# Gated recurrence and short-convolution mixer, layer norms, grouped top-2 expert layer

A Trainium2 kernel in raw Bass, and a series of changes to it. Each change is traced through the code, then its result is given.

The sync engine streams input and output weights through two `raw` buffers; the scalar and vector engines split each chunk into high and low parts, and the tensor engine adds three products per pair. Gated recurrence and short convolution give `y`, which is split the same way, projected, added to the residual and normalised. The router picks two experts per token, and one-hot matmuls in `sum_rows` build tables of gather and scatter rows for blocks of 64 tokens. Experts then run as items through a ring of weight slots and pairs of PSUM banks, first unrolled, then in a `Fori`, then unrolled again, then as overflow items. Counting semaphores order all engines, and `wait_free` holds a writer until the bank or buffer used two items back, or one back for overflow items, has been read.

## The inputs

The reference program's inputs, by name, type and shape:

~~~text
x: float32 [1, 512, 1024]
w_in: float32 [1024, 2560]
rg_conv_w: float32 [4, 512]
rg_conv_b: float32 [512]
rg_gate_a_w: float32 [8, 64, 64]
rg_gate_a_b: float32 [512]
rg_gate_x_w: float32 [8, 64, 64]
rg_gate_x_b: float32 [512]
rg_lambda: float32 [512]
sc_conv_w: float32 [3, 512]
w_out: float32 [1024, 1024]
ln1_g: float32 [1024]
ln1_b: float32 [1024]
router_group_w: float32 [1024, 4]
router_group_b: float32 [4]
router_expert_w: float32 [1024, 32]
router_expert_b: float32 [32]
exp_w_gate: float32 [32, 1024, 256]
exp_w_up: float32 [32, 1024, 256]
exp_w_down: float32 [32, 256, 1024]
ln2_g: float32 [1024]
ln2_b: float32 [1024]
~~~

## The kernel

This version passes the check below. Parts that the changes do not touch are left out, as marked.

~~~python
from contextlib import ExitStack
import concourse.bass as bass
from concourse import mybir
F32 = mybir.dt.float32
F32R = mybir.dt.float32r
BF16 = mybir.dt.bfloat16
F16 = mybir.dt.float16
U32 = mybir.dt.uint32
I32 = mybir.dt.int32
ALU = mybir.AluOpType
ACT = mybir.ActivationFunctionType
AX = mybir.AxisListType.X
P = 128
BLOCK = 64
RING = 6
FIRST = RING + 1
TOP_K = 2
RG_C = 8.0
LN_EPS = 1e-5
ALPHA = 2.0 ** 0.25
FAR = 1e30
RNE = 12582912.0
NO_ROW = 4096.0
WARM_UP_START = 20
WARM_UP_COUNTS = 30
WARM_UP_FIRST = 8
WARM_UP_EXPERTS = 4
LOG_TERMS = 9
# ... lines 29 to 32 left out
):
    _, T, D = x.shape
    RG_TAPS, D_RG = rg_conv_w.shape
    SC_TAPS, D_SC = sc_conv_w.shape
    N_GROUPS = router_group_w.shape[1]
    N_EXP, _, F = exp_w_gate.shape
    PER_GROUP = N_EXP // N_GROUPS
    NR = N_GROUPS + N_EXP
    TT = T // P
    KT = D // P
    CT = D_RG // P
    H = D // 2
    CHUNK = 2048
    WCOLS = CHUNK // KT
    N_IN = 5 * D_RG // WCOLS
    N_OUT = D * D // P // CHUNK
    N_CHUNKS = N_IN + N_OUT
    HL = 3
    PER_BLOCK = D_RG // WCOLS
    MAX_OVER = TOP_K * T // BLOCK
    ITEMS = N_EXP + MAX_OVER
    assert T == 512 and D == 1024 and D_RG == D_SC == 512 and F == 256 and N_OUT == 4
    PARAMS = RG_TAPS + 4 + SC_TAPS
    P_RGW, P_RGB, P_AB, P_XB, P_LAM, P_SCW = 0, RG_TAPS, RG_TAPS + 1, RG_TAPS + 2, RG_TAPS + 3, RG_TAPS + 4
    with ExitStack() as ctx:
        base = -(-nc.sbuf_base // 64) * 64
        place = [base]
        def at(name, shape, dt, offset):
            return nc.alloc_sbuf_tensor_at(name, shape, dt, offset=offset)
# ... lines 62 to 137 left out
        SLOT = 24576
# ... lines 139 to 148 left out
        PAD = RG_TAPS - 1
# ... lines 150 to 163 left out
        chan += 3 * 2048
        assert chan <= ring + 3 * SLOT
        w_hi = [at(f"w_hi{b}", [P, CHUNK], F32R, ring + (3 + b) * SLOT) for b in range(HL)]
        w_lo = [at(f"w_lo{b}", [P, CHUNK], F32R, ring + (3 + b) * SLOT + 8192) for b in range(HL)]
        w_hi = [w_hi[c % HL] for c in range(N_CHUNKS - 1)] + [at("w_hi_last", [P, CHUNK], F32R, spare + 8192 * (N_CHUNKS % 2))]
        w_lo = [w_lo[c % HL] for c in range(N_CHUNKS - 1)] + [at("w_lo_last", [P, CHUNK], F32R, spare + 8192 * (1 - N_CHUNKS % 2))]
        Y3 = 3
        y_first = at("y_first", [P, Y3, SLOT // 4], F32R, ring + 3 * SLOT)
        y_rest = at("y_rest", [P, 2 * KT * P], F32R, shared_y)
        y_base = ring + 5 * SLOT + 16384
        def y_cols(lo, k, skip):
            c = skip + (lo * KT + k) * P
            return slice(c, c + P)
        def y_tiles(lo, k):
            return y_first[:, :, y_cols(lo, k, 4096)], y_rest[:, y_cols(lo, k, 0)]
        def y_tile(lo, k, t):
            return y_first[:, t, y_cols(lo, k, 4096)] if t < Y3 else y_rest[:, y_cols(lo, k, 0)]
        def by_tiles(src):
            return src[:, 0:Y3 * P].rearrange("p (t n) -> p t n", t=Y3), src[:, Y3 * P:]
        par_rows = at("par_rows", [PARAMS, D_RG], F32, shared)
        iota_i = at("iota_i", [P, 120], I32, y_base + 4096)
        tanh3 = at("tanh3", [P, T], F32, y_base + 2048)
        wga = at("wga", [P, CT, 64], F32, shared_y + 4096)
        wgx = at("wgx", [P, CT, 64], F32, shared_y + 6144)
        th = [tanhs[:, j, :] for j in range(3)] + [tanh3[:, :]]
        h1 = at("h1", [P, TT, D], F32, ring + SLOT)
        ln2g = at("ln2g", [P, D], F32, ring + SLOT + 16384)
        ln2b = at("ln2b", [P, D], F32, ring + SLOT + 20480)
        pair_y = [[at(f"pair_y{k}_{t}", [P, D], F32, ring + 2 * SLOT + 4096 * (TOP_K * t + k)) for k in range(TOP_K)] for t in range(TT)]
        diag = at("diag", [P, 1 + TOP_K * TT, P], F32, ring + 3 * SLOT + 8192)
        xg = [at(f"xg{b}", [P, H], F32, spare + 2048 * b) for b in range(RING)]
        ys += [at(f"ys{b}", [P, H], F32, spare + 2048 * (RING + b - 4)) for b in range(4, RING)]
        NP = TOP_K * TT
# ... lines 197 to 212 left out
        DVE_ADDED = 1
        def z_of(t, h):
            return pair_y[t][1][:, h * H:(h + 1) * H] if t < DVE_ADDED else psum[2 * t + h][:, :]
        h1_rows = nc.dram_tensor("h1_rows", (2 * T, H), F32, kind="Internal").ap()
        y_pairs = nc.dram_tensor("y_pairs", (2 * TOP_K * T, H), F32, kind="Internal").ap()
        psum = [ctx.enter_context(nc.psum_tensor(f"bank{b}", [P, 512], F32)) for b in range(8)]
        def sem(name):
            return ctx.enter_context(nc.semaphore(name))
# ... lines 221 to 317 left out
        BLOCK_ORDER = (0, 1, 3, 4, 2)
        def w_in_chunk(c):
            col = BLOCK_ORDER[c // PER_BLOCK] * D_RG + c % PER_BLOCK * WCOLS
            return w_in[:, col:col + WCOLS].rearrange("(k p) n -> p k n", p=P)
        def w_out_chunk(c):
            h, kh = divmod(c - N_IN, 2)
            return w_out[kh * 512:(kh + 1) * 512, h * 512:(h + 1) * 512].rearrange("(k p) n -> p k n", p=P)
        def chunks_used(eng, n):
            if n <= N_IN:
                eng.wait_ge(projected, 2 * n)
            elif n == N_IN + 1:
                eng.wait_ge(out_half, 1)
            else:
                eng.wait_ge(mixed, TT)
        def static(i):
            return isinstance(i, int)
        def gu_of(w, e):
            w = w[e:e + 1] if static(e) else w[bass.ds(e, 1)]
            return w.rearrange("a (h p j) f -> p (a h) (j f)", h=2, p=P)
        def dn_of(e):
            w = exp_w_down[e:e + 1] if static(e) else exp_w_down[bass.ds(e, 1)]
            return w.rearrange("a (p j) d -> p (a j d)", p=P)
        def gu_place(s, which):
            return wgu[s][:, which, :, :].rearrange("p (h j) f -> p h (j f)", h=2)
        def slot_of(q):
            return q if q < FIRST else (q - 1) % RING
        def loads_of(q, r):
            return r + (1 if q < FIRST else (q - 1) // RING + 1)
        def rounds(engine, body):
            head, turns = FIRST + 1, (N_EXP - 1 - (FIRST + 1)) // RING
            for q in range(head):
                body(q, 0)
            with engine.Fori(0, turns) as r:
                for u in range(RING):
                    body(head + u, r)
            for q in range(head + turns * RING, N_EXP):
                body(q, 0)
        def overflow(engine, body):
            n = engine.value_load(n_over[0:1, 0:1], min_val=0, max_val=MAX_OVER)
            with engine.If(n > 0):
                with engine.Fori(0, n) as j:
                    body(j)
        def before(q, r):
            return r * 16 + 16 * (q // RING) if not static(r) else 16 * (r + q // RING)
        def mains(b):
            return 16 * len(range(b, N_EXP, RING))
        def gathered(q, r):
            return before(q, r) + (0 if q % RING == 0 else 16)
        def wait_free(eng, done, i, lag):
            if not static(i) or i >= lag:
                eng.wait_ge(done, i + 1 - lag)
        block = ctx.enter_context(nc.Block())
        @block.sync
        def _(sp_):
            def load_x(h):
                sp_.dma_start(xres[:, :, h * H:(h + 1) * H], x_rows_dram[:, h * H:(h + 1) * H].rearrange("(t p) d -> p t d", p=P)).then_inc(x_in[h], 16)
            def load_first(h):
                ks = slice(h * KT // 2, (h + 1) * KT // 2)
                sp_.dma_start(raw[0][:, :].rearrange("p (k n) -> p k n", k=KT)[:, ks, :], w_in_chunk(0)[:, ks, :]).then_inc(raw_first[h], 16)
            for h in range(2):
                load_x(h)
                load_first(h)
            for c in range(1, N_CHUNKS):
                if c >= 2:
                    sp_.wait_ge(w_hi_ready, c - 1)
                    sp_.wait_ge(w_lo_ready, c - 1)
                k = KT if c < N_IN else KT // 2
                sp_.dma_start(raw[c % 2][:, :].rearrange("p (k n) -> p k n", k=k),
                              w_in_chunk(c) if c < N_IN else w_out_chunk(c)).then_inc(raw_in[c % 2], 16)
            def load_gu(e, s, done):
                sp_.dma_start(gu_place(s, 0), gu_of(exp_w_gate, e)).then_inc(done, 16)
                sp_.dma_start(gu_place(s, 1), gu_of(exp_w_up, e)).then_inc(done, 16)
            def load_dn(e, s, done):
                sp_.dma_start(wdn[s][:, :, :].rearrange("p j d -> p (j d)"), dn_of(e)).then_inc(done, 16)
            chunks_used(sp_, N_IN)
            load_gu(0, 0, gu_in[0])
            load_dn(0, 0, dn_in[0])
            sp_.wait_ge(y_lo_ready, KT)
            for s in range(1, 3):
                load_gu(s, s, gu_in[s])
                load_dn(s, s, dn_in[s])
            first, second = (3 + c % HL for c in (N_IN, N_IN + 1))
            last, = {3, 4, 5} - {first, second}
            chunks_used(sp_, N_IN + 1)
            load_gu(first, first, gu_in[first])
            chunks_used(sp_, N_IN + 2)
            load_gu(second, second, gu_in[second])
            for t in range(Y3):
                sp_.wait_ge(mixed, TT + t + 1)
                load_dn(3 + t, 3 + t, dn_in[3 + t])
            sp_.wait_ge(mixed, 2 * TT)
            load_gu(last, last, gu_in[last])
            sp_.wait_ge(h1_ready, 2 * TT)
            load_dn(RING, RING, dn_in[RING])
            sp_.wait_ge(h1_stored, 16 * TT)
            sp_.wait_ge(first_summed, 2)
            load_gu(RING, RING, gu_in[RING])
            def refill(q, r):
                i = q + r * RING
                done = i - RING + (0 if static(r) and q < FIRST + RING else 1)
                s = slot_of(q)
                sp_.wait_ge(gu_summed, done)
                load_gu(i, s, gu_in[s])
                sp_.wait_ge(dn_summed, done)
                load_dn(i, s, dn_in[s])
# ... lines 423 to 433 left out
            def load_over(j):
                e = sp_.value_load(over_exp_i[0:1, bass.ds(j, 1)], min_val=0, max_val=N_EXP - 1)
                sp_.wait_ge(dn_summed, j + N_EXP)
                load_gu(e, 0, gu_in[0])
                load_dn(e, 0, dn_in[0])
# ... lines 439 to 447 left out
            for t in range(TT):
                for k in range(TOP_K):
                    src = y_pairs[2 * (k * T + t * P):2 * (k * T + (t + 1) * P), :]
                    sp_.dma_start(pair_y[t][k][:, :], src.rearrange("(p a) h -> p (a h)", a=2)).then_inc(pairs_in[t][k], 16)
            for t in range(TT - 1):
                sp_.wait_ge(out_ready_pool, t + 1)
# ... lines 454 to 460 left out
        @block.gpsimd
        def _(pool):
            pool.memset(ident[:, :], 0.0).then_inc(ident_done, 1)
            pool.wait_ge(ident_done, 1)
            pool.affine_select(out=ident[:, :], in_=ident[:, :], compare_op=ALU.not_equal, fill=1.0,
                               base=0, pattern=[[-1, P]], channel_multiplier=1).then_inc(ident_done, 1)
            pool.memset(tri[:, :], 1.0).then_inc(const_pool, 1)
            pool.memset(ones[:, :], 1.0).then_inc(const_pool, 1)
            pool.iota(iota_i[:, 0:N_GROUPS], pattern=[[-1, N_GROUPS]], base=N_GROUPS, channel_multiplier=0).then_inc(const_pool, 1)
            pool.iota(iota_i[:, 4:4 + N_EXP], pattern=[[-1, N_EXP]], base=N_EXP, channel_multiplier=0).then_inc(const_pool, 1)
            pool.iota(iota_i[:, 36:36 + BLOCK], pattern=[[1, BLOCK]], base=0, channel_multiplier=0).then_inc(const_pool, 1)
            for k in range(TOP_K):
                pool.iota(iota_i[:, 100 + TT * k:100 + TT * (k + 1)], pattern=[[2 * P, TT]], base=-int(NO_ROW), channel_multiplier=2).then_inc(const_pool, 1)
            pool.iota(iota_i[:, 108:116], pattern=[[2 * P, TOP_K * TT]], base=-int(NO_ROW), channel_multiplier=2).then_inc(const_pool, 1)
            pool.memset(iota_i[:, 116:120], int(NO_ROW)).then_inc(const_pool, 1)
            pool.wait_ge(const_pool, 9)
            pool.affine_select(out=tri[:, :], in_=tri[:, :], compare_op=ALU.is_gt, fill=0.0,
                               base=0, pattern=[[1, P]], channel_multiplier=-1).then_inc(const_pool, 1)
            pool.wait_ge(const_pool, 10)
            pool.memset(iota_i[64:128, 116:117], int(NO_ROW) + 1).then_inc(const_pool, 1)
            pool.wait_ge(const_pool, 11)
            pool.memset(zeros[:, :], 0.0).then_inc(const_pool, 1)
            pool.memset(held[:, :], 1.0).then_inc(pool_chain, 1)
            pool.wait_ge(const_pool, 12)
            pool.tensor_copy(iota_f[:, :], iota_i[:, :]).then_inc(const_done, 1)
            for j in range(CT):
                pool.memset(rg_pad[j][:, 0:PAD], 0.0).then_inc(pads_zero, 1)
            pool.wait_ge(raw_first[1], 16)
            for w, dst in ((rg_gate_a_w, wga), (rg_gate_x_w, wgx)):
                pool.dma_start(dst[:, :, :], w.rearrange("(a b) i j -> (b i) a j", b=2)).then_inc(gates_in, 16)
            pool.dma_start(ln_g[:, :], row(ln1_g).to_broadcast([P, D])).then_inc(ln1_in, 16)
            pool.dma_start(ln_b[:, :], row(ln1_b).to_broadcast([P, D])).then_inc(ln1_in, 16)
# ... lines 493 to 499 left out
            for t in range(TT):
                if t == TT - 1:
                    pool.wait_ge(mixed, 2 * TT)
                    for b in range(1, RING):
                        pool.memset(xg[b][:, :], 0.0).then_inc(xg_zero, 1)
                pool.wait_ge(h1_ready, 2 * t + 2)
                pool.dma_start(h1_rows[2 * t * P:2 * (t + 1) * P, :].rearrange("(p a) h -> p (a h)", a=2), xres[:, t, :]).then_inc(h1_stored, 16)
            pool.wait_ge(routed, TT)
            for b in range(2):
                pool.memset(hid[b][:, :], 0.0).then_inc(hid_zero, 1)
            pool.wait_ge(xg_zero, RING - 1)
            pool.wait_ge(h1_stored, 16 * TT)
            pool.wait_ge(rows_ready, 1)
            def gather(b, rows):
                pool.indirect_dma_start(out=xg[b][:, :], out_offset=None, in_=h1_rows,
                                        in_offset=bass.IndirectOffsetOnAxis(ap=rows, axis=0),
                                        bounds_check=2 * T - 1, oob_is_err=False).then_inc(x_gathered[b], 16)
            def scatter(b, rows):
                pool.indirect_dma_start(out=y_pairs, out_offset=bass.IndirectOffsetOnAxis(ap=rows, axis=0),
                                        in_=ys[b][:, :], in_offset=None,
                                        bounds_check=2 * TOP_K * T - 1, oob_is_err=False).then_inc(y_scattered[b], 16)
            for i in range(1, RING):
                gather(i, x_rows[:, i:i + 1])
            SCATTER_LAG = 2
# ... lines 524 to 559 left out
        def _(act):
            for n, v in enumerate((rg_conv_w, row(rg_conv_b), row(rg_gate_a_b), row(rg_gate_x_b), row(rg_lambda), sc_conv_w)):
                at_row = (P_RGW, P_RGB, P_AB, P_XB, P_LAM, P_SCW)[n]
                act.dma_start(par_rows[at_row:at_row + v.shape[0], :], v).then_inc(params_in, 16)
            def first_cols(t, h):
                return t[:, h * CHUNK // 2:(h + 1) * CHUNK // 2]
            def split_hi_first(h):
                act.wait_ge(raw_first[h], 16)
                act.activation(first_cols(w_hi[0], h), first_cols(raw[0], h), ACT.Copy).then_inc((w_hi_first, w_hi_ready)[h], 1)
            def split_hi(c):
                act.wait_ge(raw_in[c % 2], 16 * (c // 2 + c % 2))
                if c == N_CHUNKS - 1:
                    act.wait_ge(w_lo_ready, c)
                elif c >= HL:
                    chunks_used(act, c - HL + 1)
                act.activation(w_hi[c][:, :], raw[c % 2][:, :], ACT.Copy).then_inc(w_hi_ready, 1)
            for k in range(KT):
                if k == KT // 2:
                    split_hi_first(1)
                act.wait_ge(x_turned, k + 1)
                act.activation(xT_hi[:, k, :], psum[k][:, :], ACT.Copy).then_inc(xT_hi_ready, 1)
                if k == 0:
                    split_hi_first(0)
            def evacuate(c, func, dst):
                for n in range(2):
                    act.wait_ge(projected, 2 * c + n + 1)
                    act.activation(dst[2 * (c % 2) + n], psum[(2 * c + n) % 4][:, :], func).then_inc(act_evacuated, 1)
            def y_split_hi(k, src):
                act.wait_ge(y_ready, k + 1)
                dst, parts = y_tiles(0, k), by_tiles(src)
                act.activation(dst[0], parts[0], ACT.Copy)
                act.activation(dst[1], parts[1], ACT.Copy).then_inc(y_hi_ready, 1)
            split_hi(1)
            act.wait_ge(par_ready, 1)
            act.activation(sp[:, 0, :], par[:, :, P_LAM], ACT.Abs).then_inc(lam_abs, 1)
            act.wait_ge(lam_abs, 1)
            act.activation(sp[:, 1, :], sp[:, 0, :], ACT.Exp, scale=-1.0).then_inc(lam_exp, 1)
            pad_dst = [t[:, PAD:PAD + T] for t in rg_pad]
# ... lines 598 to 630 left out
            def copy_h1T(t):
                for n in range(2):
                    act.wait_ge(h1_turned, 2 * t + n + 1)
                    if t >= 2:
                        act.wait_ge(logits_summed, t - 1)
                    act.activation(h1T[t % 2][:, 4 * n:4 * n + 4, :], psum[4 + 2 * (t % 2) + n][:, :], ACT.Copy).then_inc(h1T_ready, 1)
# ... lines 637 to 645 left out
            def gate(i, b, lag):
                act.wait_ge(gu_summed, i + 1)
                wait_free(act, hid_ready, i, lag)
                act.activation(gated[b][:, :], psum[2 + b][0:BLOCK, 0:F], ACT.Silu).then_inc(gated_ready, 1)
            def copy_y(i, b, yb, scattered):
                act.wait_ge(dn_summed, i + 1)
                if not static(scattered) or scattered > 0:
                    act.wait_ge(y_scattered[yb], scattered)
                act.activation(ys[yb][:, :], psum[6 + b][:, :], ACT.Copy).then_inc(y_copied, 1)
            def copy_main_y(q, r):
                copy_y(q + r * RING, q % 2, q % RING, before(q, r))
            def act_item(q, r):
                if q == N_EXP - 1:
                    copy_main_y(q - 1, r)
                gate(q + r * RING, q % 2, 2)
                if 1 <= q < N_EXP - 1:
                    copy_main_y(q - 1, r)
            rounds(act, act_item)
            copy_main_y(N_EXP - 1, 0)
            def act_over(j):
                gate(j + N_EXP, 0, 1)
                copy_y(j + N_EXP, 0, 0, 16 * j + mains(0))
# ... lines 668 to 681 left out
        def _(pe):
            def keep_busy(bank, n):
                for _ in range(n):
                    pe.transpose(bank[:, 0:P], ident[:, :], ident[:, :])
            pe.wait_ge(ident_done, 2)
            keep_busy(psum[7], WARM_UP_START)
            def turn_x_columns(h):
                pe.wait_ge(x_in[h], 16)
                for k in range(h * KT // 2, (h + 1) * KT // 2):
                    for t in range(TT):
                        mm = pe.transpose(psum[k][:, t * P:(t + 1) * P], xres[:, t, k * P:(k + 1) * P], ident[:, :])
                    mm.then_inc(x_turned, 1)
            turn_x_columns(0)
            def products(dst, a_hi, a_lo, b_hi, b_lo, start, stop):
                pe.matmul(dst, a_hi, b_hi, start=start, stop=False)
                pe.matmul(dst, a_hi, b_lo, start=False, stop=False)
                return pe.matmul(dst, a_lo, b_hi, start=False, stop=stop)
            for c in range(N_IN):
# ... lines 700 to 735 left out
                if c in (3, 4):
                    pe.wait_ge(gates_in, 32)
                    for j in range(2 * c - 6, 2 * c - 4):
                        pe.wait_ge(xc_ready, j + 1)
# ... lines 740 to 745 left out
                        mm.then_inc(gates_summed, 1)
            def out_products(c, t, first, last):
                hi, lo = (w[c][:, :].rearrange("p (k n) -> p k n", k=4) for w in (w_hi, w_lo))
                kh = (c - N_IN) % 2
                bank = psum[(4 if c - N_IN < 2 else 0) + t]
                for k in range(4):
                    mm = products(bank[:, :], y_tile(0, 4 * kh + k, t), y_tile(1, 4 * kh + k, t), hi[:, k, :], lo[:, k, :],
                                  first and k == 0, last and k == 3)
                return mm
            for c in (N_IN, N_IN + 1):
                pe.wait_ge(w_hi_ready, c + 1)
                pe.wait_ge(w_lo_ready, c + 1)
                kh = (c - N_IN) % 2
                pe.wait_ge(y_hi_ready, CT * (kh + 1))
                pe.wait_ge(y_lo_ready, CT * (kh + 1))
                for t in range(TT):
                    mm = out_products(c, t, kh == 0, kh == 1)
                    if kh == 1:
                        mm.then_inc(mixed, 1)
                    elif t == TT - 1:
                        mm.then_inc(out_half, 1)
# ... lines 767 to 769 left out
            def turn_h1(t):
                if t >= 2:
                    pe.wait_ge(h1T_ready, 2 * (t - 1))
                for n in range(2):
                    pe.wait_ge(h1_ready, 2 * t + n + 1)
                    for k in range(4):
                        mm = pe.transpose(psum[4 + 2 * (t % 2) + n][:, k * P:(k + 1) * P], xres[:, t, (4 * n + k) * P:(4 * n + k + 1) * P], ident[:, :])
                    mm.then_inc(h1_turned, 1)
            def router(t):
                if t == 0:
# ... lines 780 to 786 left out
            for t in range(TT):
                out_products(N_IN + 2, t, True, False)
                out_products(N_IN + 3, t, False, True).then_inc(mixed, 1)
                if t >= 2:
                    turn_h1(t - 2)
# ... lines 792 to 802 left out
                for q in range(min(t, TT)):
                    mm = pe.matmul(dst, ones[:, :], chosen_b[:, q, :], start=q == 0, stop=t == TT and q == TT - 1)
                if t < TT:
                    mm = pe.matmul(dst, tri[:, :], chosen_b[:, t, :], start=t == 0, stop=True)
            mm.then_inc(counted, 1)
            keep_busy(psum[7], WARM_UP_FIRST)
            def sum_rows(bank, slots, hots):
                for n in range(NP):
                    for half in range(2):
                        mm = pe.matmul(psum[bank][half * BLOCK:(half + 1) * BLOCK, 0:hots.shape[2]], slots[:, n, :], hots[:, n, :],
                                       start=n == 0, stop=n == NP - 1)
                return mm
            def take_first(n):
                cols = slice(n * F, (n + 1) * F)
                for t in range(TT):
                    for h in range(2):
                        mm = pe.matmul(psum[4 + n][h * BLOCK:(h + 1) * BLOCK, 0:F], hot_first[:, t, :],
                                       xres[:, t, h * H:(h + 1) * H][:, cols], start=t == 0, stop=t == TT - 1)
                mm.then_inc(first_summed, 1)
            pe.wait_ge(first_hot, TT)
            take_first(0)
            take_first(1)
            pe.wait_ge(hot_ready, 2)
            sum_rows(1, hot_slot, hot_x).then_inc(table_summed, 1)
            pe.wait_ge(hot_ready, 3)
            sum_rows(6, hot_slot, hot_y).then_inc(table_summed, 1)
            def turn_x(i, b, g, lag, filled, count):
                pe.wait_ge(filled, count)
                wait_free(pe, xTg_ready, i, lag)
                for j in range(4):
                    rows = xg[g][:, :].rearrange("p (m j) -> p j m", j=4)[:, j, :]
                    mm = pe.transpose(psum[b][:, j * P:(j + 1) * P], rows, ident[:, :])
                mm.then_inc(xg_turned, 1)
            def gate_up(i, s, b, lag, loads):
                pe.wait_ge(gu_in[s], 32 * loads)
                pe.wait_ge(xTg_ready, i + 1)
                wait_free(pe, hid_ready, i, lag)
                for k in range(KT):
                    h, j = divmod(k, 4)
                    for which in range(2):
                        mm = pe.matmul(psum[2 + b][BLOCK * which:BLOCK * which + BLOCK, 0:F],
                                       xTg[b][:, j, h * BLOCK:(h + 1) * BLOCK], wgu[s][:, which, k, :],
                                       start=k == 0, stop=k == KT - 1)
                mm.then_inc(gu_summed, 1)
            def turn_hid(i, b, lag):
                pe.wait_ge(hid_ready, i + 1)
                wait_free(pe, hidT_ready, i, lag)
                for j in range(2):
                    cols = hid[b][:, :].rearrange("p (m j) -> p j m", j=2)[:, j, :]
                    mm = pe.transpose(psum[4 + b][:, j * P:(j + 1) * P], cols, ident[:, :])
                mm.then_inc(hid_turned, 1)
            def down(i, s, b, lag, loads):
                pe.wait_ge(dn_in[s], 16 * loads)
                pe.wait_ge(hidT_ready, i + 1)
                wait_free(pe, y_copied, i, lag)
                for j in range(2):
                    for n in range(2):
# ... lines 860 to 862 left out
            def turn_main_x(q, r):
                turn_x(q + r * RING, q % 2, q % RING, 2, x_gathered[q % RING], gathered(q, r))
            def main_down(q, r):
                down(q + r * RING, slot_of(q), q % 2, 2, loads_of(q, r))
            def pe_item(q, r):
                if q > 0 and (not static(r) or q + 1 < N_EXP):
                    turn_main_x(q + 1, r)
                if q == N_EXP - 1:
                    main_down(q - 1, r)
                gate_up(q + r * RING, slot_of(q), q % 2, 2, loads_of(q, r))
                if q == 0:
                    turn_main_x(1, 0)
                    pe.wait_ge(over_hot_ready, 2)
                    sum_rows(3, over_slot, over_x_hot).then_inc(over_summed, 1)
                    sum_rows(7, over_slot, over_y_hot).then_inc(over_summed, 1)
                if 1 <= q < N_EXP - 1:
                    main_down(q - 1, r)
                turn_hid(q + r * RING, q % 2, 2)
            keep_busy(psum[7], WARM_UP_EXPERTS)
            turn_x(0, 0, 0, 2, first_copied, 2)
            rounds(pe, pe_item)
            main_down(N_EXP - 1, 0)
            def pe_over(j):
                i, loads = j + N_EXP, j + 1 + sum(slot_of(q) == 0 for q in range(N_EXP))
                turn_x(i, 0, 0, 1, x_gathered[0], 16 * j + mains(0))
                gate_up(i, 0, 0, 1, loads)
                turn_hid(i, 0, 1)
                down(i, 0, 0, 1, loads)
# ... lines 891 to 909 left out
        def _(dve_):
            v = dve_
            chain = [0]
            def link(ins):
                chain[0] += 1
                ins.then_inc(dve, 1)
                v.wait_ge(dve, chain[0])
            def split_lo(c):
                v.wait_ge(w_hi_ready, c + 1)
                v.tensor_tensor(w_lo[c][:, :], raw[c % 2][:, :], w_hi[c][:, :], ALU.subtract).then_inc(w_lo_ready, 1)
            def step(ins):
                chain[0] += 1
                ins.then_inc(dve, 1)
            def before_last():
                v.wait_ge(dve, chain[0] - 1)
            def split_lo_first(h):
                cols = slice(h * CHUNK // 2, (h + 1) * CHUNK // 2)
                v.wait_ge((w_hi_first, w_hi_ready)[h], 1)
                v.tensor_tensor(w_lo[0][:, cols], raw[0][:, cols], w_hi[0][:, cols], ALU.subtract).then_inc((w_lo_first, w_lo_ready)[h], 1)
# ... lines 929 to 952 left out
            link(v.tensor_scalar(nc8[:, :], tmp, RG_C, None, ALU.mult))
            v.tensor_scalar(c8[:, :], tmp, -RG_C, None, ALU.mult).then_inc(c8_ready, 1)
            def taps(dst, src, j, first, n, bias, done=None):
                w = lambda i: par[:, j, first + i:first + i + 1]
                if bias is None:
# ... lines 958 to 966 left out
            def rg_conv(j):
                v.wait_ge(act_evacuated, j + 1)
                v.wait_ge(pads_zero, j + 1)
                taps(conv[j][:, 0:T], lambda i: rg_pad[j][:, i:i + T], j, P_RGW, RG_TAPS, par[:, j, P_RGB:P_RGB + 1], xc_ready)
            def drive(j):
                a, u, m = gr[j][:, :], gi[j][:, :], conv[j][:, 0:T]
                v.wait_ge(decay_in, j + 1)
                link(v.tensor_tensor(u, u, m, ALU.mult))
                link(v.tensor_tensor(m, a, a, ALU.mult))
                v.scalar_tensor_tensor(out=m, in0=m, scalar=1.0, in1=th[j], op0=ALU.add, op1=ALU.mult).then_inc(drive_sq, 1)
            def recurrence(j):
                a, u, m = gr[j][:, :], gi[j][:, :], conv[j][:, 0:T]
                v.wait_ge(drive_root, j + 1)
                link(v.tensor_tensor(u, u, m, ALU.mult))
                link(v.tensor_tensor_scan(m, a, u, 0.0, ALU.mult, ALU.add))
                v.tensor_tensor(th[j], m, gelu_g[:, j, :], ALU.mult).then_inc(y_ready, 1)
# ... lines 983 to 988 left out
                taps(sc_conv[j][:, :], lambda i: sc_pad[j][:, i:i + T], j, P_SCW, SC_TAPS, None)
            def y_short(j):
                v.wait_ge(projected, 16 + j + 1)
                v.tensor_tensor(y_sc[j][:, :], psum[j % 4][:, :], sc_conv[j][:, :], ALU.mult).then_inc(y_ready, 1)
            def y_split_lo(k, src):
                v.wait_ge(y_hi_ready, k + 1)
                hi, dst, parts = y_tiles(0, k), y_tiles(1, k), by_tiles(src)
                v.tensor_tensor(dst[0], parts[0], hi[0], ALU.subtract)
                v.tensor_tensor(dst[1], parts[1], hi[1], ALU.subtract).then_inc(y_lo_ready, 1)
            for s in range(N_CHUNKS - 2):
                split_lo(s + 2)
                if s in (1, 2):
                    rg_conv(2 * s - 2)
                    rg_conv(2 * s - 1)
                if s == 5:
# ... lines 1004 to 1020 left out
            def residual(n):
                h, t = divmod(n, TT)
                part = xres[:, t, h * H:(h + 1) * H]
                v.wait_ge(mixed, n + 1)
                link(v.scalar_tensor_tensor(out=part, in0=part, scalar=ALPHA, in1=psum[(4, 0)[h] + t][:, :], op0=ALU.mult, op1=ALU.add))
                link(v.bn_stats(stats[:, t, h, :], part))
            def take_moments(t, var_done):
                link(v.bn_aggr(moments[:, t, :], stats[:, t, :, :]))
                v.tensor_scalar(rstd[:, t:t + 1], moments[:, t, 1:2], LN_EPS, None, ALU.add).then_inc(var_done, 1)
            def take_logits(t):
                v.wait_ge(logits_summed, t + 1)
                v.tensor_tensor(logits[:, t, :], psum[t][:, 0:NR], rbias[:, :], ALU.add).then_inc(routed, 1)
# ... lines 1033 to 1055 left out
            HALVES = [slice(0, TT // 2), slice(TT // 2, TT)]
            by_group = lambda ap: ap.rearrange("p t (g n) -> p t g n", g=N_GROUPS)
            def in_halves(instruction):
                for ts in HALVES:
                    before_last()
                    step(instruction(ts))
            def first_max(values, top, key, key_top, hot, key_down, n):
                in_halves(lambda ts: v.tensor_reduce(top[:, ts], values[:, ts, :], AX, ALU.max))
                in_halves(lambda ts: v.tensor_tensor(key[:, ts, :], values[:, ts, :], over_n(top[:, ts], n), ALU.is_equal))
                in_halves(lambda ts: v.tensor_tensor(key[:, ts, :], key[:, ts, :], down_of(key_down, n), ALU.mult))
                in_halves(lambda ts: v.tensor_reduce(key_top[:, ts], key[:, ts, :], AX, ALU.max))
                in_halves(lambda ts: v.tensor_tensor(hot[:, ts, :], key[:, ts, :], over_n(key_top[:, ts], n), ALU.is_equal))
# ... lines 1068 to 1077 left out
            v.tensor_tensor(chosen_b[:, :, :], chosen[:, 0, :, :], chosen[:, 1, :, :], ALU.add).then_inc(chosen_ready, 1)
            v.tensor_tensor(gexp[:, :, :], g_logits, gmax[:, :].unsqueeze(2).to_broadcast([P, TT, N_GROUPS]), ALU.subtract).then_inc(gdiff_ready, 1)
            v.tensor_tensor(vdiff[:, :], vtop[:, 1, :], vtop[:, 0, :], ALU.subtract).then_inc(gdiff_ready, 1)
            pairs = lambda ap: ap.rearrange("p k t e -> p (k t) e")
            per_pair = lambda ap, n: ap.unsqueeze(2).to_broadcast([P, NP, n])
            v.tensor_tensor(hot_x[:, :, :], pairs(chosen[:, :, :, :]), per_pair(x_place, N_EXP), ALU.mult).then_inc(hot_ready, 1)
            v.wait_ge(counted, 1)
            counts = psum[0][:, 0:TT * N_EXP].rearrange("p (t e) -> p t e", t=TT).unsqueeze(1).to_broadcast([P, TOP_K, TT, N_EXP])
            totals = psum[0][:, TT * N_EXP:(TT + 1) * N_EXP]
            for t in range(TT):
                v.scalar_tensor_tensor(out=hot_first[:, t, :], in0=up_slot, scalar=psum[0][:, t * N_EXP:t * N_EXP + 1],
                                       in1=chosen_b[:, t, 0:1].to_broadcast([P, BLOCK]), op0=ALU.is_equal, op1=ALU.mult).then_inc(first_hot, 1)
            link(v.tensor_tensor(prod[:, :, :, :], counts, chosen[:, :, :, :], ALU.mult))
            link(v.tensor_reduce(rank[:, :], pairs(prod[:, :, :, :]), AX, ALU.add))
            v.tensor_tensor(hot_slot[:, :, :], up_slot.unsqueeze(1).to_broadcast([P, NP, BLOCK]), per_pair(rank[:, :], BLOCK), ALU.is_equal).then_inc(hot_ready, 1)
            v.tensor_tensor(hot_y[:, :, :], pairs(chosen[:, :, :, :]), per_pair(y_place, N_EXP), ALU.mult).then_inc(hot_ready, 1)
            def copy_xT(i, b, lag):
                v.wait_ge(xg_turned, i + 1)
                wait_free(v, gu_summed, i, lag)
                v.tensor_copy(xTg[b][:, :, :], psum[b][:, :].rearrange("p (j m) -> p j m", j=4)).then_inc(xTg_ready, 1)
            down_half = (BLOCK - 1) / (2.0 * BLOCK)
            step(v.tensor_scalar(extra[:, :], totals, 1.0 / BLOCK, -1.0 / BLOCK - down_half, ALU.mult, ALU.add))
            step(v.tensor_scalar(blk[:, :], rank[:, :], 1.0 / BLOCK, -down_half, ALU.mult, ALU.add))
            before_last()
            step(v.tensor_scalar(extra[:, :], extra[:, :], RNE, -RNE, ALU.add, ALU.add))
            before_last()
            step(v.tensor_scalar(blk[:, :], blk[:, :], RNE, -RNE, ALU.add, ALU.add))
            for n in range(2):
                v.wait_ge(first_summed, n + 1)
                v.tensor_copy(xg[0][:, n * F:(n + 1) * F], psum[4 + n][:, 0:F]).then_inc(first_copied, 1)
            v.wait_ge(table_summed, 1)
            v.tensor_scalar(x_rows[:, 0:N_EXP], psum[1][:, 0:N_EXP], half_no_row, None, ALU.add).then_inc(rows_ready, 1)
            v.wait_ge(hid_zero, 2)
            copy_xT(0, 0, 2)
            v.wait_ge(table_summed, 2)
            v.tensor_scalar(y_rows[:, 0:N_EXP], psum[6][:, 0:N_EXP], half_no_row, None, ALU.add).then_inc(rows_ready, 1)
            v.wait_ge(dve, chain[0])
            step(v.tensor_scalar(extra[:, :], extra[:, :], 0.0, None, ALU.max))
            step(v.scalar_tensor_tensor(out=slot[:, :], in0=blk[:, :], scalar=-float(BLOCK), in1=rank[:, :], op0=ALU.mult, op1=ALU.add))
            before_last()
            link(v.tensor_tensor_scan(extra_sum[:, :], extra[:, :], zeros[:, :], 0.0, ALU.add, ALU.add))
            link(v.tensor_tensor(extra_base[:, :], extra_sum[:, :], extra[:, :], ALU.subtract))
# ... lines 1120 to 1122 left out
            link(v.scalar_tensor_tensor(out=item[:, :], in0=blk[:, :], scalar=0.0, in1=item[:, :], op0=ALU.is_gt, op1=ALU.mult))
            def find_over():
                link(v.tensor_tensor(over_match[:, :, :], up_slot[:, 1:1 + MAX_OVER].unsqueeze(1).to_broadcast([P, NP, MAX_OVER]),
                                     per_pair(item[:, :], MAX_OVER), ALU.is_equal))
                v.tensor_tensor(over_slot[:, :, :], up_slot.unsqueeze(1).to_broadcast([P, NP, BLOCK]), per_pair(slot[:, :], BLOCK), ALU.is_equal)
                v.tensor_tensor(over_x_hot[:, :, :], over_match[:, :, :], per_pair(x_place, MAX_OVER), ALU.mult).then_inc(over_hot_ready, 1)
                v.tensor_tensor(over_y_hot[:, :, :], over_match[:, :, :], per_pair(y_place, MAX_OVER), ALU.mult).then_inc(over_hot_ready, 1)
                link(v.tensor_copy(n_over[:, :], extra_sum[0:1, N_EXP - 1:N_EXP]))
                link(v.tensor_tensor(over_cmp[:, :, :], extra_sum[0:1, :].unsqueeze(1).to_broadcast([1, MAX_OVER, N_EXP]),
                                     up_slot[0:1, 0:MAX_OVER].unsqueeze(2).to_broadcast([1, MAX_OVER, N_EXP]), ALU.is_le))
                link(v.tensor_reduce(over_exp[:, :], over_cmp[:, :, :], AX, ALU.add))
                link(v.tensor_copy(over_exp_i[:, :], over_exp[:, :]))
            def take_over():
                v.wait_ge(over_summed, 1)
                v.tensor_scalar(x_rows[:, N_EXP:ITEMS], psum[3][:, 0:MAX_OVER], half_no_row, None, ALU.add).then_inc(rows_ready, 1)
                v.wait_ge(over_summed, 2)
                v.tensor_scalar(y_rows[:, N_EXP:ITEMS], psum[7][:, 0:MAX_OVER], half_no_row, None, ALU.add).then_inc(rows_ready, 1)
            def take_weights():
                v.wait_ge(gexp_ready, 2)
                link(v.tensor_reduce(gsum[:, :], gexp[:, :, :], AX, ALU.add))
                link(v.tensor_scalar(wsum[:, :], vexp[:, :], 1.0, None, ALU.add))
                link(v.tensor_tensor(wsum[:, :], wsum[:, :], gsum[:, :], ALU.mult))
                link(v.reciprocal(weight[:, 0, :], wsum[:, :]))
                v.tensor_tensor(weight[:, 1, :], weight[:, 0, :], vexp[:, :], ALU.mult).then_inc(weights_ready, 1)
            def make_hid(i, b, lag):
                v.wait_ge(gated_ready, i + 1)
                wait_free(v, hid_turned, i, lag)
                v.tensor_tensor(hid[b][0:BLOCK, :], gated[b][:, :], psum[2 + b][BLOCK:2 * BLOCK, 0:F], ALU.mult).then_inc(hid_ready, 1)
            def copy_hidT(i, b, lag):
                v.wait_ge(hid_turned, i + 1)
                wait_free(v, dn_summed, i, lag)
                v.tensor_copy(hidT[b][:, :, :], psum[4 + b][:, 0:2 * P].rearrange("p (j m) -> p j m", j=2)[:, :, 0:BLOCK]).then_inc(hidT_ready, 1)
            def dve_item(q, r):
                i = q + r * RING
                if q == 0:
                    find_over()
                if q == 1:
                    take_weights()
                if not static(r) or q + 1 < N_EXP:
                    copy_xT(i + 1, (q + 1) % 2, 2)
                if q == 0:
                    take_over()
                make_hid(i, q % 2, 2)
                copy_hidT(i, q % 2, 2)
            rounds(v, dve_item)
            def dve_over(j):
                i = j + N_EXP
                copy_xT(i, 0, 1)
                make_hid(i, 0, 1)
                copy_hidT(i, 0, 1)
            overflow(v, dve_over)
            v.wait_ge(ln2_in, 32)
            for t in range(TT):
# ... lines 1176 to 1186 left out
                link(v.bn_aggr(moments[:, t, :], stats[:, t, :, :]))
                v.tensor_scalar(rstd[:, t:t + 1], moments[:, t, 1:2], LN_EPS, None, ALU.add).then_inc(var2_ready, 1)
                halves = (0, 1) if t == TT - 1 else (1,)
                for h in halves:
# ... lines 1191 to 1202 left out
_INS = ["x", "w_in", "rg_conv_w", "rg_conv_b", "rg_gate_a_w", "rg_gate_a_b", "rg_gate_x_w", "rg_gate_x_b",
        "rg_lambda", "sc_conv_w", "w_out", "ln1_g", "ln1_b", "router_group_w", "router_group_b",
        "router_expert_w", "router_expert_b", "exp_w_gate", "exp_w_up", "exp_w_down", "ln2_g", "ln2_b"]
def kernel(**inputs):
# ... lines 1207 to 1212 left out
    for name in _INS:
        a = _np.ascontiguousarray(inputs[name])
        arrays[f"in_{name}"] = a
        args.append(nc.dram_tensor(f"in_{name}", a.shape, _mybir.dt.from_np(a.dtype), kind="ExternalInput").ap())
    shape = tuple(inputs["x"].shape)
    args.append(nc.dram_tensor("out_0", shape, _mybir.dt.float32, kind="ExternalOutput").ap())
# ... lines 1219 to 1222 left out
~~~

## The check

Each version is built for the chip and then run in the instruction-level simulator with its race detector on. The run must end, and the outputs must be finite and agree with the reference within bounds. A version can fail by a data race (a PSUM bank conflict among them), a semaphore race, a deadlock, NaN or inf, wrong values, a read of memory that it has not written, or a refusal by the build. The simulator fills memory that was never written with NaN and refuses most reads of bytes that still belong to an earlier tile.

## Change 1, to the kernel above

~~~diff
--- before.py
+++ after.py
@@ -825,7 +825,7 @@
             pe.wait_ge(hot_ready, 2)
             sum_rows(1, hot_slot, hot_x).then_inc(table_summed, 1)
             pe.wait_ge(hot_ready, 3)
-            sum_rows(6, hot_slot, hot_y).then_inc(table_summed, 1)
+            sum_rows(2, hot_slot, hot_y).then_inc(table_summed, 1)
             def turn_x(i, b, g, lag, filled, count):
                 pe.wait_ge(filled, count)
                 wait_free(pe, xTg_ready, i, lag)
@@ -1091,6 +1091,11 @@
             link(v.tensor_reduce(rank[:, :], pairs(prod[:, :, :, :]), AX, ALU.add))
             v.tensor_tensor(hot_slot[:, :, :], up_slot.unsqueeze(1).to_broadcast([P, NP, BLOCK]), per_pair(rank[:, :], BLOCK), ALU.is_equal).then_inc(hot_ready, 1)
             v.tensor_tensor(hot_y[:, :, :], pairs(chosen[:, :, :, :]), per_pair(y_place, N_EXP), ALU.mult).then_inc(hot_ready, 1)
+            for n in range(2):
+                v.wait_ge(first_summed, n + 1)
+                v.tensor_copy(xg[0][:, n * F:(n + 1) * F], psum[4 + n][:, 0:F]).then_inc(first_copied, 1)
+            v.wait_ge(table_summed, 1)
+            v.tensor_scalar(x_rows[:, 0:N_EXP], psum[1][:, 0:N_EXP], half_no_row, None, ALU.add).then_inc(rows_ready, 1)
             def copy_xT(i, b, lag):
                 v.wait_ge(xg_turned, i + 1)
                 wait_free(v, gu_summed, i, lag)
@@ -1102,11 +1107,6 @@
             step(v.tensor_scalar(extra[:, :], extra[:, :], RNE, -RNE, ALU.add, ALU.add))
             before_last()
             step(v.tensor_scalar(blk[:, :], blk[:, :], RNE, -RNE, ALU.add, ALU.add))
-            for n in range(2):
-                v.wait_ge(first_summed, n + 1)
-                v.tensor_copy(xg[0][:, n * F:(n + 1) * F], psum[4 + n][:, 0:F]).then_inc(first_copied, 1)
-            v.wait_ge(table_summed, 1)
-            v.tensor_scalar(x_rows[:, 0:N_EXP], psum[1][:, 0:N_EXP], half_no_row, None, ALU.add).then_inc(rows_ready, 1)
             v.wait_ge(hid_zero, 2)
             copy_xT(0, 0, 2)
             v.wait_ge(table_summed, 2)
~~~

The hot_y sum goes to psum[2] instead of psum[6], and the vector engine's copies into xg[0] and its x_rows write move ahead of the extra and blk steps. Two things are to be checked: whether the bank that sum_rows fills from hot_y is the bank y_rows is read from, and whether the moved waits on first_summed and table_summed depend on no later vector work.

`sum_rows(2, hot_slot, hot_y)` fills bank 2, while the `y_rows` instruction still reads `psum[6][:, 0:N_EXP]`. The row indices it makes are wrong, a fault that shows only once a scatter uses them. The moved waits rest on `first_hot` at TT and `hot_ready` at 2. All four `first_hot` increments and all three `hot_ready` increments belong to vector instructions issued earlier, so these waits close no circle.

A third place decides. `totals` is a slice of `psum[0]`, and the step that reads it into `extra` now stands behind both copies into `xg[0]`. On the tensor engine `turn_x(0, 0, 0, 2, first_copied, 2)` waits for `first_copied` at 2 alone, because `wait_free` gives no wait for i = 0 with lag 2. It then transposes over all 512 columns of `psum[0]`.

The second copy supplies that 2 while the read of `totals` is still ahead on the vector queue. No semaphore separates the write from the read, and the page "PSUM — Partial Sum Buffer" of the Trainium skill makes two engines in one bank and quadrant at the same time a collision. This race comes before any `y_rows` index is used.

Verdict: it fails with a data race.

Result: the version failed with a data race.

~~~text
PsumBankConflict: PSUM bank conflict (core 0): PE WRITE(bank0) and the earlier DVE READ(bank0) both use PSUM bank 0, partitions 0-31, and nothing orders them: the earlier instruction is DVE instruction #214 and engine PE is only synchronized with DVE instructions through #212. Two engines may not access one 2048-byte PSUM bank within the same 32-partition quadrant at the same time, reads included and whether or not their bytes overlap (here partitions 0-127 on DVE and 0-127 on PE): the bank is one single-ported RAM per partition and the hardware does not arbitrate. On trn2 the NEFF runs to completion and NRT reports TRAINIUM_NC_ERROR_TYPE_PSUM_COLLISION (NRT_EXEC_COMPLETED_WITH_ERR, code 1004), a colliding read can return corrupted data and a colliding Activation or DVE write is mostly dropped; measured for every pairing of a PE write, an Activation read or write and a DVE read or write in one block, clean across quadrants and across banks. Order the two with a semaphore wait, or put them on different banks. (neuron-cc's scheduler fences such pairs, in a pass concourse does not run; Tile serializes the accesses to each PSUM bank.)
[cut]
~~~

## Change 2, to the kernel above

~~~diff
--- before.py
+++ after.py
@@ -1110,7 +1110,7 @@
             v.wait_ge(hid_zero, 2)
             copy_xT(0, 0, 2)
             v.wait_ge(table_summed, 2)
-            v.tensor_scalar(y_rows[:, 0:N_EXP], psum[6][:, 0:N_EXP], half_no_row, None, ALU.add).then_inc(rows_ready, 1)
+            v.tensor_scalar(y_rows[:, 0:N_EXP], psum[2][:, 0:N_EXP], half_no_row, None, ALU.add).then_inc(rows_ready, 1)
             v.wait_ge(dve, chain[0])
             step(v.tensor_scalar(extra[:, :], extra[:, :], 0.0, None, ALU.max))
             step(v.scalar_tensor_tensor(out=slot[:, :], in0=blk[:, :], scalar=-float(BLOCK), in1=rank[:, :], op0=ALU.mult, op1=ALU.add))
~~~

The vector engine computes y_rows for the main items from psum[2] instead of psum[6]. Two things are to be checked: whether psum[2] holds the hot_y sum when table_summed reaches 2, and whether gate_up for item 0, which writes psum[2] after copy_xT(0, 0, 2), is kept apart from that read.

The second `table_summed` increment comes from `sum_rows(6, hot_slot, hot_y)`, which writes bank 6. Bank 2 was used for the logits that `take_logits` reads at t = 2. At `table_summed` 2 the bank now read holds no `hot_y` sum, so `y_rows` gets meaningless indices. That fault shows only when a scatter uses them.

On the vector engine `copy_xT(0, 0, 2)` comes first and raises `xTg_ready` to 1; the `psum[2]` read follows. Its wait for `table_summed` at 2 adds nothing, since the tensor engine made both sums before the `turn_x` that `copy_xT` waited for. On the tensor engine `gate_up` for item 0 waits for `gu_in[0]` at 32 and `xTg_ready` at 1; `wait_free` on `hid_ready` gives no wait for i = 0 with lag 2. It then writes `psum[2 + b]`, bank 2, first on partitions 0 to 63.

`xTg_ready` comes from the instruction ahead of the read, so it does not show that the read is over. The vector read on partitions 0 to 127 and the matmul share bank and quadrants unordered, which is a data race at the first `gate_up`.

Verdict: it fails with a data race.

Result: the version failed with a data race.

~~~text
PsumBankConflict: PSUM bank conflict (core 0): PE WRITE(bank2) and the earlier DVE READ(bank2) both use PSUM bank 2, partitions 0-31, and nothing orders them: the earlier instruction is DVE instruction #219 and engine PE is only synchronized with DVE instructions through #218. Two engines may not access one 2048-byte PSUM bank within the same 32-partition quadrant at the same time, reads included and whether or not their bytes overlap (here partitions 0-127 on DVE and 0-63 on PE): the bank is one single-ported RAM per partition and the hardware does not arbitrate. On trn2 the NEFF runs to completion and NRT reports TRAINIUM_NC_ERROR_TYPE_PSUM_COLLISION (NRT_EXEC_COMPLETED_WITH_ERR, code 1004), a colliding read can return corrupted data and a colliding Activation or DVE write is mostly dropped; measured for every pairing of a PE write, an Activation read or write and a DVE read or write in one block, clean across quadrants and across banks. Order the two with a semaphore wait, or put them on different banks. (neuron-cc's scheduler fences such pairs, in a pass concourse does not run; Tile serializes the accesses to each PSUM bank.)
[cut]
~~~

## Change 3, to the kernel above

~~~diff
--- before.py
+++ after.py
@@ -825,7 +825,7 @@
             pe.wait_ge(hot_ready, 2)
             sum_rows(1, hot_slot, hot_x).then_inc(table_summed, 1)
             pe.wait_ge(hot_ready, 3)
-            sum_rows(6, hot_slot, hot_y).then_inc(table_summed, 1)
+            sum_rows(2, hot_slot, hot_y).then_inc(table_summed, 1)
             def turn_x(i, b, g, lag, filled, count):
                 pe.wait_ge(filled, count)
                 wait_free(pe, xTg_ready, i, lag)
~~~

The tensor engine writes the hot_y sum to psum[2] instead of psum[6]. Two things are to be checked: whether every earlier reader of psum[2], such as take_logits, has finished when sum_rows writes it, and whether the bank read into y_rows after table_summed reaches 2 is the bank that holds the hot_y sum.

Bank 2 is read by `take_logits` at t = 2, on the vector engine. The call `sum_rows(2, hot_slot, hot_y)` stands behind `pe.wait_ge(hot_ready, 3)`, whose third increment is on the vector instruction that builds `hot_y` from `chosen`, and `chosen` comes from those logits. VectorE's queue is strict FIFO, so that reader is done; earlier readers of the bank precede the logits matmuls that the tensor engine wrote there, and the first place holds. The next writer, `gate_up` for item 0, is on the tensor engine itself.

The vector engine waits for `table_summed` at 2 and then reads `psum[6][:, 0:N_EXP]`. Bank 6 holds no table: `turn_h1` writes bank `4 + 2 * (t % 2) + n`, which is 6 for t = 3 and n = 0, so transposed normalised rows of `xres` lie there. A true entry carries twice its row minus 4096, which `half_no_row`, built from `NO_ROW`, cancels.

Values of normalised size leave indices near 4096, past `bounds_check=2 * TOP_K * T - 1`, 2047. With `oob_is_err=False` the scatter drops those rows. `y_pairs` is internal DRAM, and the rows that the main items should have filled stay unwritten, so the loads into `pair_y` read NaN.

Verdict: it produces NaN or inf.

Result: the version produced NaN or inf.

~~~text
NonfiniteError: y_pairs has 131072 nan elements, 100%
~~~

## Change 4, to the kernel above

~~~diff
--- before.py
+++ after.py
@@ -806,10 +806,10 @@
                     mm = pe.matmul(dst, tri[:, :], chosen_b[:, t, :], start=t == 0, stop=True)
             mm.then_inc(counted, 1)
             keep_busy(psum[7], WARM_UP_FIRST)
-            def sum_rows(bank, slots, hots):
+            def sum_rows(bank, col, slots, hots):
                 for n in range(NP):
                     for half in range(2):
-                        mm = pe.matmul(psum[bank][half * BLOCK:(half + 1) * BLOCK, 0:hots.shape[2]], slots[:, n, :], hots[:, n, :],
+                        mm = pe.matmul(psum[bank][half * BLOCK:(half + 1) * BLOCK, col:col + hots.shape[2]], slots[:, n, :], hots[:, n, :],
                                        start=n == 0, stop=n == NP - 1)
                 return mm
             def take_first(n):
@@ -821,11 +821,11 @@
                 mm.then_inc(first_summed, 1)
             pe.wait_ge(first_hot, TT)
             take_first(0)
+            pe.wait_ge(hot_ready, 2)
+            sum_rows(1, 0, hot_slot, hot_x).then_inc(table_summed, 1)
             take_first(1)
-            pe.wait_ge(hot_ready, 2)
-            sum_rows(1, hot_slot, hot_x).then_inc(table_summed, 1)
             pe.wait_ge(hot_ready, 3)
-            sum_rows(6, hot_slot, hot_y).then_inc(table_summed, 1)
+            sum_rows(6, 0, hot_slot, hot_y).then_inc(table_summed, 1)
             def turn_x(i, b, g, lag, filled, count):
                 pe.wait_ge(filled, count)
                 wait_free(pe, xTg_ready, i, lag)
@@ -872,9 +872,10 @@
                 gate_up(q + r * RING, slot_of(q), q % 2, 2, loads_of(q, r))
                 if q == 0:
                     turn_main_x(1, 0)
+                if q == 2:
                     pe.wait_ge(over_hot_ready, 2)
-                    sum_rows(3, over_slot, over_x_hot).then_inc(over_summed, 1)
-                    sum_rows(7, over_slot, over_y_hot).then_inc(over_summed, 1)
+                    sum_rows(3, 0, over_slot, over_x_hot)
+                    sum_rows(3, MAX_OVER, over_slot, over_y_hot).then_inc(over_summed, 1)
                 if 1 <= q < N_EXP - 1:
                     main_down(q - 1, r)
                 turn_hid(q + r * RING, q % 2, 2)
@@ -1105,8 +1106,9 @@
             for n in range(2):
                 v.wait_ge(first_summed, n + 1)
                 v.tensor_copy(xg[0][:, n * F:(n + 1) * F], psum[4 + n][:, 0:F]).then_inc(first_copied, 1)
-            v.wait_ge(table_summed, 1)
-            v.tensor_scalar(x_rows[:, 0:N_EXP], psum[1][:, 0:N_EXP], half_no_row, None, ALU.add).then_inc(rows_ready, 1)
+                if n == 0:
+                    v.wait_ge(table_summed, 1)
+                    v.tensor_scalar(x_rows[:, 0:N_EXP], psum[1][:, 0:N_EXP], half_no_row, None, ALU.add).then_inc(rows_ready, 1)
             v.wait_ge(hid_zero, 2)
             copy_xT(0, 0, 2)
             v.wait_ge(table_summed, 2)
@@ -1135,8 +1137,7 @@
             def take_over():
                 v.wait_ge(over_summed, 1)
                 v.tensor_scalar(x_rows[:, N_EXP:ITEMS], psum[3][:, 0:MAX_OVER], half_no_row, None, ALU.add).then_inc(rows_ready, 1)
-                v.wait_ge(over_summed, 2)
-                v.tensor_scalar(y_rows[:, N_EXP:ITEMS], psum[7][:, 0:MAX_OVER], half_no_row, None, ALU.add).then_inc(rows_ready, 1)
+                v.tensor_scalar(y_rows[:, N_EXP:ITEMS], psum[3][:, MAX_OVER:2 * MAX_OVER], half_no_row, None, ALU.add).then_inc(rows_ready, 1)
             def take_weights():
                 v.wait_ge(gexp_ready, 2)
                 link(v.tensor_reduce(gsum[:, :], gexp[:, :, :], AX, ALU.add))
@@ -1154,14 +1155,14 @@
                 v.tensor_copy(hidT[b][:, :, :], psum[4 + b][:, 0:2 * P].rearrange("p (j m) -> p j m", j=2)[:, :, 0:BLOCK]).then_inc(hidT_ready, 1)
             def dve_item(q, r):
                 i = q + r * RING
-                if q == 0:
-                    find_over()
-                if q == 1:
-                    take_weights()
                 if not static(r) or q + 1 < N_EXP:
                     copy_xT(i + 1, (q + 1) % 2, 2)
-                if q == 0:
+                if q == 1:
+                    find_over()
+                if q == 2:
                     take_over()
+                if q == 3:
+                    take_weights()
                 make_hid(i, q % 2, 2)
                 copy_hidT(i, q % 2, 2)
             rounds(v, dve_item)
~~~

The change sums x_rows' table before take_first(1), puts both overflow tables in psum[3] at q == 2, and moves find_over, take_over and take_weights to later items. Two things are to be checked: whether the second sum_rows into psum[3] leaves the first table intact under one over_summed increment, and whether psum[3] is ordered against make_hid of item 1 and gate_up of item 3.

MAX_OVER is 2 * 512 / 64 = 16, so the two sums fill columns 0 to 15 and 16 to 31 of `psum[3]`. The second group's matmuls with `start=n == 0` clear written-bits in their bank and quadrants, but the page "PSUM — Partial Sum Buffer" of the Trainium skill says that data stays. The first group has made all 16 of its matmuls by then, so nothing accumulates into it again. Matmuls complete in program order, so the one `over_summed` on the last covers both tables, and `take_over` reads exactly those column ranges.

Before `q == 2` the tensor engine ran `turn_hid` for item 1, which waits for `hid_ready` at 2. `make_hid` of item 1 gives that after reading `psum[3]`, itself behind `gated_ready` at 2 from the scalar reader, so the bank is free. Afterwards `turn_hid` for item 2 waits for `hid_ready` at 3. `make_hid` of item 2 follows `take_over` on the vector FIFO, so `gate_up` of item 3 finds both reads done. `find_over` in item 1 needs no sum from item 2, so `over_hot_ready` reaches 2 and no circle forms.

Verdict: it passes the check.

Result: the version passed the check.
